# A change to a kernel

A Trainium2 kernel in raw Bass. Each change is traced through the code before it is run; then its result is given, and at the end why.

## The inputs

From the reference program:

~~~python
D_MODEL = 1024
BATCH = 1
SEQ = 256
DEPTH = 1
CHUNK = 64
D_MIX = D_MODEL
D_CONV = D_MIX // 2
CONV_K = 3
D_SSM = D_MIX - D_CONV
SSM_HEADDIM = 64
SSM_HEADS = D_SSM // SSM_HEADDIM
SSM_GROUPS = 2
SSM_STATE = 128
SSM_CONV_K = 4
D_XBC = D_SSM + 2 * SSM_GROUPS * SSM_STATE
D_IN_PROJ = 3 * D_CONV + D_SSM + D_XBC + SSM_HEADS
N_EXPERTS = 64
TOP_K = 8
N_EXPERT_GROUPS = 8
TOPK_GROUPS = 4
D_EXPERT = 256
D_SHARED = 256
ROUTED_SCALE = 2.5
EPS = 1e-6
kernel_name = "hybrid_conv_ssd_moe_adaln_block"
_drawn_inputs = setup_inputs
def setup_inputs(seed: int = 0) -> dict:
    key = jax.random.key(seed)
    ks = iter(jax.random.split(key, 32))
    L = DEPTH
    def nrm(shape, scale):
        return jax.random.normal(next(ks), shape, jnp.float32) * scale
    x = nrm((BATCH, SEQ, D_MODEL), 1.0)
    c = nrm((BATCH, D_MODEL), 1.0)
    w_ada = nrm((L, D_MODEL, 6 * D_MODEL), 0.5 * D_MODEL ** -0.5)
    b_ada = nrm((L, 6 * D_MODEL), 0.02)
    norm_mix_g = 1.0 + nrm((L, D_MODEL), 0.02)
    w_in = nrm((L, D_MODEL, D_IN_PROJ), D_MODEL ** -0.5)
    conv_a_w = nrm((L, CONV_K, D_CONV), CONV_K ** -0.5)
    ssm_conv_w = nrm((L, SSM_CONV_K, D_XBC), SSM_CONV_K ** -0.5)
    ssm_conv_b = nrm((L, D_XBC), 0.02)
    dt0 = jnp.exp(jax.random.uniform(next(ks), (L, SSM_HEADS), jnp.float32, math.log(1e-3), math.log(1e-1)))
    ssm_dt_bias = dt0 + jnp.log(-jnp.expm1(-dt0))
    ssm_a_log = jnp.log(jax.random.uniform(next(ks), (L, SSM_HEADS), jnp.float32, 1.0, 16.0))
    ssm_d = 1.0 + nrm((L, SSM_HEADS), 0.1)
    ssm_norm_g = 1.0 + nrm((L, D_SSM), 0.02)
    w_out = nrm((L, D_MIX, D_MODEL), D_MIX ** -0.5)
    norm_ffn_g = 1.0 + nrm((L, D_MODEL), 0.02)
    w_router = nrm((L, D_MODEL, N_EXPERTS), D_MODEL ** -0.5)
    router_bias = nrm((L, N_EXPERTS), 0.01)
    we_gate = nrm((L, N_EXPERTS, D_MODEL, D_EXPERT), D_MODEL ** -0.5)
    we_up = nrm((L, N_EXPERTS, D_MODEL, D_EXPERT), D_MODEL ** -0.5)
    we_down = nrm((L, N_EXPERTS, D_EXPERT, D_MODEL), D_EXPERT ** -0.5)
    ws_gate = nrm((L, D_MODEL, D_SHARED), D_MODEL ** -0.5)
    ws_up = nrm((L, D_MODEL, D_SHARED), D_MODEL ** -0.5)
    ws_down = nrm((L, D_SHARED, D_MODEL), D_SHARED ** -0.5)
    norm_final_g = 1.0 + nrm((D_MODEL,), 0.02)
    return {"x": x, "c": c, "w_ada": w_ada, "b_ada": b_ada, "norm_mix_g": norm_mix_g,
            "w_in": w_in, "conv_a_w": conv_a_w, "ssm_conv_w": ssm_conv_w, "ssm_conv_b": ssm_conv_b,
            "ssm_dt_bias": ssm_dt_bias, "ssm_a_log": ssm_a_log, "ssm_d": ssm_d, "ssm_norm_g": ssm_norm_g,
            "w_out": w_out, "norm_ffn_g": norm_ffn_g, "w_router": w_router, "router_bias": router_bias,
            "we_gate": we_gate, "we_up": we_up, "we_down": we_down,
            "ws_gate": ws_gate, "ws_up": ws_up, "ws_down": ws_down, "norm_final_g": norm_final_g}
def setup_inputs(seed=0):
    import zlib
    import numpy as np
    out = dict(_drawn_inputs(seed))
    spreads = {}
    factors = {}
    for name, (base, spread) in spreads.items():
        noise = np.random.default_rng([zlib.crc32(name.encode()), seed]).standard_normal(out[name].shape)
        drawn = base * np.exp(spread * noise) if base else spread * noise
        out[name] = __import__('jax').numpy.asarray(drawn.astype(out[name].dtype))
    for name, factor in factors.items():
        out[name] = (out[name] * factor).astype(out[name].dtype)
    return out
~~~

## The kernel

This version passes the check below. Parts that the changes do not touch are left out, as marked.

~~~python
from contextlib import ExitStack
import concourse.bass as bass
from concourse import mybir
P = 128
F32 = mybir.dt.float32
BF16 = mybir.dt.bfloat16
F32R = mybir.dt.float32r
U32 = mybir.dt.uint32
ALU = mybir.AluOpType
ACT = mybir.ActivationFunctionType
AX = mybir.AxisListType
D = 1024
KD = D // P
TT = 2
TOK = TT * P
# ... lines 16 to 23 left out
CK = 3
# ... lines 25 to 30 left out
FE = 256
FT = FE // P
# ... lines 33 to 83 left out
A, I, O, S = "ada", "in", "out", "shared"
# ... lines 85 to 101 left out
def build(nc, x, c, w_ada, b_ada, norm_mix_g, w_in, conv_a_w, ssm_conv_w, ssm_conv_b, ssm_dt_bias,
          ssm_a_log, ssm_d, ssm_norm_g, w_out, norm_ffn_g, w_router, router_bias, we_gate, we_up,
          we_down, ws_gate, ws_up, ws_down, norm_final_g, out):
    with ExitStack() as ctx:
# ... lines 106 to 159 left out
        PS = ctx.enter_context(nc.psum_tensor("PS", [P, 8, 512], F32))
# ... lines 161 to 170 left out
        CC = part(CBLK * 258).rearrange("p (b n) -> p b n", b=CBLK)
# ... lines 172 to 189 left out
        HTT = part(2 * FE).rearrange("p (b n) -> p b n", b=2)
# ... lines 191 to 196 left out
        H2P = part(2 * D).rearrange("p (t n) -> p t n", t=TT)
        SH = XTf[:, 0:TT * D].rearrange("p (t n) -> p t n", t=TT)
        H2HI = nc.alloc_sbuf_tensor_at("H2HI", [P, TT, D], F32R, offset=h2_at)
        H2LO = nc.alloc_sbuf_tensor_at("H2LO", [P, TT, D], F32R, offset=h2_at + 4 * TT * D)
# ... lines 201 to 206 left out
        ring4 = nc.alloc_sbuf_tensor_at("ring4", [P, GU + FT * D], F32, offset=hT_at)
# ... lines 208 to 286 left out
        h2_ready = sem("h2_ready")
        h2hi_ready = sem("h2hi_ready")
        h2lo_ready = sem("h2lo_ready")
# ... lines 290 to 300 left out
        shT_ps = sem("shT_ps")
        shT_ready = sem("shT_ready")
        sy_ps = sem("sy_ps")
# ... lines 304 to 314 left out
        order_ready = sem("order_ready")
# ... lines 316 to 355 left out
        def bank(b):
            return PS[:, b, :]
# ... lines 358 to 366 left out
        def down_w(s):
            return slot_mem(s)[:, GU:GU + FT * D].rearrange("p (c n) -> p c n", c=FT)
        def gu_cols(w, k, c=None):
            cols = w[:, :, k, :].rearrange("p a (n c) -> p a c n", c=FT)
# ... lines 371 to 403 left out
        def _(sp):
            def load_gate_up(s, wg, wu, done):
                sp.dma_start(slot_mem(s)[:, 0:GU // 2], wg.rearrange("(p k) n -> p (k n)", p=P)).then_inc(done, 16)
                sp.dma_start(slot_mem(s)[:, GU // 2:GU], wu.rearrange("(p k) n -> p (k n)", p=P)).then_inc(done, 16)
            def load_down(s, wd, done):
                sp.dma_start(down_w(s), wd.rearrange("(p c) n -> p c n", p=P)).then_inc(done, 16)
            sp.dma_start(ccol[:], c[0].rearrange("(p k) -> p k", p=P)).then_inc(ccol_in, 16)
            user = {}
            nin = 0
            for n, (what, j, s) in enumerate(LOADS):
                if s in user:
                    sp.wait_ge(*user[s])
                if what == A:
                    user[s] = (ada_used, j + 1) if j < 3 else (ada_acc, j - 2)
                    c0, (k0, k1) = ADA_COLS * (j // 3), ADA_K[j % 3]
                    sp.dma_start(ada_w(n), w_ada[0, :, c0:c0 + ADA_COLS].rearrange("(p k) n -> p k n", p=P)[:, k0:k1, :]
                                 ).then_inc(loaded[s], 16)
                    if j == 0:
                        sp.dma_start(X[:], x[0].rearrange("(t p) d -> p t d", p=P)).then_inc(x_in, 16)
                        sp.wait_ge(small_issued, 1)
                elif what == I:
                    nin += 1
                    user[s] = (proj_mm, 6 * nin)
                    w = LASTP if j == 3 else PIECE
                    dst = ring[:, s, 0:KD * w].rearrange("p (k n) -> p k n", k=KD)
                    src = w_in[0, :, PIECE * j:PIECE * j + w].rearrange("(k p) n -> p k n", p=P)
                    if j == 3:
                        sp.dma_start(dst[:, :, LATE:w], src[:, :, LATE:w]).then_inc(in3_late, 16)
                        sp.dma_start(dst[:, :, 0:LATE], src[:, :, 0:LATE]).then_inc(loaded[s], 16)
                    else:
                        sp.dma_start(dst, src).then_inc(loaded[s], 16)
                elif what == O:
                    user[s] = (mix_ps, 2 * TT)
                    k0, k1 = OUT_K[j]
                    sp.dma_start(ring[:, s, 0:(k1 - k0) * D].rearrange("p (k n) -> p k n", n=D),
# ... lines 439 to 445 stand in the diff
                return sp.value_load(order[0:1, q - FIXED:q - FIXED + 1], min_val=0, max_val=NE - 1)
            for q in range(FIXED):
                s = SLOT[q]
                sp.wait_ge(*user[s])
                load_gate_up(s, we_gate[0, q], we_up[0, q], gu_loaded[s])
                load_down(s, we_down[0, q], down_loaded[s])
            sp.wait_ge(order_ready, 1)
            before = None
            for q in range(FIXED, NE):
                s = SLOT[q]
                e = expert(q)
                if q >= NSLOT:
                    sp.wait_ge(gu_done, POS_OF[PROC[q - NSLOT]] + 1)
                elif s == NSLOT - 1:
                    sp.wait_ge(h2_ready, TT)
                    sp.wait_ge(sgu_ps, TT)
                elif s == slot_of(load_no(S, 0)):
                    sp.wait_ge(sgu_ps, TT)
                else:
                    sp.wait_ge(*user[s])
                load_gate_up(s, we_gate[0, e], we_up[0, e], gu_loaded[s])
                if before is not None:
# ... lines 468 to 474 stand in the diff
            load_down(SLOT[NE - 1], we_down[0, before], down_loaded[SLOT[NE - 1]])
            sp.wait_ge(order_ready, 2)
            over = sp.value_load(oflag[0:1, 0:1], min_val=0, max_val=1)
            with sp.If(over > 0):
                for r in range(2):
                    with sp.Fori(0, NE) as e:
                        sp.wait_ge(more_done, e + (NE * r + 1))
                        load_gate_up(0, we_gate[0, e], we_up[0, e], more_loaded)
                        load_down(0, we_down[0, e], more_loaded)
            with sp.Else():
                sp.nop()
            for t in range(TT):
                sp.wait_ge(out_ready, t + 1)
                sp.dma_start(out[0, t * P:(t + 1) * P, :], X[:, t, :]).then_inc(stored, 16)
            sp.wait_ge(stored, 16 * TT)
        @block.gpsimd
        def _(pool):
# ... lines 492 to 515 left out
            link(pool.memset(RT[:], 0.0))
            link(pool.tensor_copy(RT[:, :, :, 0], tokid[:].unsqueeze(2).to_broadcast([P, TT, NE])))
            link(pool.memset(XPf, 0.0))
            pool.memset(CC, 0.0).then_inc(consts, 1)
            link(pool.iota(slotsn[:], pattern=[[0, 2], [1, P // 2]], base=0, channel_multiplier=0,
                           allow_small_or_imprecise_dtypes=True))
            link(pool.iota(tokrow, pattern=[[1, TOK]], base=0, channel_multiplier=0,
                           allow_small_or_imprecise_dtypes=True))
            link(pool.iota(tierow[:], pattern=[[-1, NE]], base=0, channel_multiplier=0,
                           allow_small_or_imprecise_dtypes=True))
            link(pool.memset(tierow[:, 0:FIXED], -BIG))
            link(pool.iota(tiecol[:], pattern=[[0, 1]], base=0, channel_multiplier=-1,
                           allow_small_or_imprecise_dtypes=True))
            link(pool.memset(tiecol[0:FIXED, :], -BIG))
            link(pool.memset(capcol[:], 32.0))
            link(pool.memset(capcol[0:FIXED, :], float(ROWS_OF[FIXED - 1])))
            link(pool.memset(capcol[0:1, :], float(ROWS_OF[0])))
            link(pool.iota(idcol[:], pattern=[[0, 1]], base=1, channel_multiplier=1,
# ... lines 534 to 546 stand in the diff
                               pattern=[[0, 2], [1000, 2], [1, 32]], base=-1000 * sub,
                               channel_multiplier=0, allow_small_or_imprecise_dtypes=True))
                link(pool.iota(slotsm[:, sub, :], pattern=[[1, P]], base=-96 * sub, channel_multiplier=0,
                               allow_small_or_imprecise_dtypes=True))
                link(pool.memset(slotsm[:, sub, 96 * (1 - sub):128 - 32 * sub], -1000.0))
            pool.wait_ge(table_ready, 1)
            pool.wait_ge(order_ready, 1)
            def number(q):
                return bass.ds(pool.value_load(order[0:1, q - FIXED:q - FIXED + 1], min_val=0, max_val=NE - 1), 1)
            for i in range(len(UNITS)):
                if i:
                    pool.wait_ge(slot_ps, i)
                for u, q in enumerate(of_unit(i)):
                    if q >= FIXED:
                        pool.tensor_copy(rcur[:, :, u:u + 1], rankm[:, :, number(q)]).then_inc(cur_copied, 1)
                if i == 0:
                    pool.wait_ge(rt_ready, 3)
                for u, q in enumerate(of_unit(i)):
# ... lines 565 to 567 left out
        def _(act):
# ... lines 569 to 596 left out
            for b in range(4):
                act.copy(hT[:, 2 * b:2 * b + 2, :].rearrange("p k n -> p (k n)"), bank(2 + b)).then_inc(xnT_ready, 1)
# ... lines 599 to 643 left out
                        silu_conv(b)
                if q in (16, 17):
                    for n, v in ([(1, 0)] if q == 16 else [(2, 2), (3, 1)]):
                        act.wait_ge(decay_in, n)
                        act.activation(E[:, v, :, :], E[:, v, :, :], ACT.Exp).then_inc(decay_ready, 1)
                if q == 22:
                    act.wait_ge(yms_ready, 1)
                    act.activation(RSB[:, 0, :], RSB[:, 0, :], ACT.Sqrt).then_inc(ystd_ready, 1)
            def copy_mod_rows(rows):
                for r in rows:
                    act.wait_ge(modrow_ps, r + 1)
                    act.copy(MOD[:, 2 * D + 512 * r:2 * D + 512 * r + 512],
                             bank(r % 2)).then_inc(modrow_ready, 1)
            copy_mod_rows(range(6))
            def high_part(t):
                act.copy(H2HI[:, t, :].rearrange("p (k q) -> p k q", k=KD),
                         H2P[:, t, :].rearrange("p (q k) -> p k q", k=KD)).then_inc(h2hi_ready, 1)
# ... lines 661 to 685 stand in the diff
                act.copy(HTT[:, t, :], PS[:, 5, 0:FE]).then_inc(shT_ready, 1)
            shared_hT(0)
            shared_silu(1)
            shared_hT(1)
            def copy_xT(i, pairs):
                for j in pairs:
                    if j % 2 == 0:
                        _, w = unit_cols(i)
                        act.wait_ge(xT_ps, 4 * i + j + 1)
                        act.copy(XT[:, i % 2, 2 * j:2 * j + 2, 0:w],
                                 bank(xt_bank(4 * i + j)).rearrange("p (k n) -> p k n", k=2)[:, :, 0:w]).then_inc(xT_act, 1)
            def silu_gate(p):
                w = FE // 2 * halves(p)
                act.wait_ge(gu_done, p + 1)
                if p:
                    act.wait_ge(hid_ready, p)
                act.activation(SG[:, p % 2, 0:w], PS[:, 6, 0:w], ACT.Silu).then_inc(sg_ready, 1)
            def copy_hidT(p):
                w = FE // 2 * halves(p)
                act.wait_ge(hidT_ps, p + 1)
                act.copy(HTT[:, p % 2, 0:w], PS[:, 7, 0:w]).then_inc(hidT_ready, 1)
            def y_high(p, h):
                act.wait_ge(down_ps, parts_before(p) + h + 1)
                act.copy(y_part(YHI, p, h), bank(5)).then_inc(yhi_ready, 1)
            copy_xT(0, range(4))
            silu_gate(0)
            copy_hidT(0)
            for p in range(NPOS):
# ... lines 714 to 717 left out
                for pairs in gather_steps(p):
                    copy_xT(UNIT_OF[p] + 1, pairs)
# ... lines 720 to 725 left out
            with act.If(over > 0):
                for r in range(2):
                    with act.Fori(0, NE) as e:
                        for half in range(2):
                            act.wait_ge(more_xT_ps, e * 2 + (2 * NE * r + half + 1))
                            act.copy(XTf[:, 512 * half:512 * half + 512], bank(4)).then_inc(more_xT, 1)
# ... lines 732 to 734 left out
                        act.copy(HTT[:, 0, :], PS[:, 7, 0:FE]).then_inc(more_hidT, 1)
                        for half in range(2):
                            act.wait_ge(more_down_ps, e * 2 + (2 * NE * r + half + 1))
                            act.copy(YHI[:, 512 * half:512 * half + 512], bank(5)).then_inc(more_yhi, 1)
# ... lines 739 to 746 left out
        def _(dve):
            counts = {}
            def signal(ins, s):
                ins.then_inc(s, 1)
                counts[id(s)] = counts.get(id(s), 0) + 1
                return counts[id(s)]
            def link(ins, s=None):
                s = dve_step if s is None else s
                dve.wait_ge(s, signal(ins, s))
            def ada(j):
# ... lines 757 to 761 left out
                for k in range(k0, k1):
                    ins = dve.scalar_tensor_tensor(out=dst, in0=w[:, k - k0, :], scalar=ccol[:, k:k + 1], in1=dst,
# ... lines 764 to 770 left out
            dve.tensor_copy(mod1, bank(1)).then_inc(mod1_ready, 1)
# ... lines 772 to 778 left out
            for k in range(0, KD, 2):
                ins = dve.tensor_scalar(hT[:, k, :], hT[:, k, :], AB1[:, k:k + 1], AB1[:, KD + k:KD + k + 1],
                                        ALU.mult, ALU.add)
                signal(ins, h1_ready)
# ... lines 783 to 822 left out
            def gated_conv(b):
                dve.wait_ge(proj_evac, max(evac[4 + b], evac[8 + b], evac[b]))
                cc = CC[:, b, CK - 1:CK - 1 + TOK]
                link(dve.tensor_tensor(cc, cc, CU[:, b, :], ALU.mult))
# ... lines 827 to 831 left out
                signal(dve.tensor_tensor(YC[:, b, :], YC[:, b, :], CB[:, b, :], ALU.mult), ya_ready)
# ... lines 833 to 843 left out
            link(dve.tensor_tensor(csv[:, 3 * NH:4 * NH], csv[:, 2 * NH:3 * NH], csv[:, 0:NH], ALU.subtract), cs_ready)
# ... lines 845 to 848 left out
            for t in range(TT):
                signal(dve.tensor_tensor(DTX[:, t, :].rearrange("p (h n) -> p h n", h=NH),
                                         bank(t).rearrange("p (h n) -> p h n", h=NH),
                                         dt_[:, t * NH:(t + 1) * NH].unsqueeze(2).to_broadcast([P, NH, HD]),
                                         ALU.mult), dtx_ready)
            for t in range(TT):
                dve.wait_ge(csrow_ps, t + 1)
                for v in ([0] if t == 0 else [2, 1]):
                    for h in range(NH):
                        src = PS[:, h // 4, (h % 4) * P:(h % 4) * P + P]
                        if v != 1:
                            ins = dve.tensor_scalar(E[:, v, h, :], src, csv[:, t * NH + h:t * NH + h + 1], 0.0,
                                                    ALU.subtract, ALU.min)
# ... lines 862 to 866 left out
                        signal(ins, decay_in)
                dve.wait_ge(decay_in, 1 + 2 * t)
                signal(dve.memset(small[:, 10:11], 0.0), csrow_used)
            dve.wait_ge(cb_ps, 1)
            for g in range(NG):
                for v in range(3):
                    src = PS[:, g, v * P:(v + 1) * P]
                    if v != 1:
                        ins = dve.tensor_tensor(CBT[:, v, g, :], src, tri[:], ALU.mult)
                    else:
                        ins = dve.tensor_copy(CBT[:, v, g, :], src)
                    signal(ins, cb_used)
            dve.wait_ge(cb_used, 3 * NG)
            dve.wait_ge(decay_ready, 3)
            for v in range(3):
                for g in range(NG):
                    e = E[:, v, HPG * g:HPG * g + HPG, :]
                    signal(dve.tensor_tensor(e, e, CBT[:, v, g, :].unsqueeze(1).to_broadcast([P, HPG, P]),
# ... lines 885 to 888 left out
            for b in range(CBLK):
                src = PS[:, b // 2, (b % 2) * TOK:(b % 2) * TOK + TOK]
                signal(dve.scalar_tensor_tensor(out=YC[:, CBLK + b, :], in0=XC[:, b, :], scalar=dskip[:, b:b + 1],
# ... lines 892 to 902 left out
            for b in range(CBLK):
                signal(dve.scalar_tensor_tensor(out=YC[:, CBLK + b, :], in0=YC[:, CBLK + b, :],
# ... lines 905 to 911 left out
            for t in range(TT):
                for h in range(2):
                    r = 2 * t + h
                    cols = slice(512 * h, 512 * h + 512)
                    dve.wait_ge(mix_ps, r + 1)
                    link(dve.tensor_tensor(T1[:, t, cols], bank(2 + r), MOD[:, 2 * D + 512 * h:2 * D + 512 * h + 512],
                                           ALU.mult))
                    link(dve.tensor_tensor(X[:, t, cols], X[:, t, cols], T1[:, t, cols], ALU.add), x2_ready)
                if t == 0:
                    dve.wait_ge(gains_in, 16 * 3)
                    dve.wait_ge(modrow_ready, 6)
                    link(dve.scalar_tensor_tensor(out=MOD[:, 4 * D:5 * D], in0=MOD[:, 4 * D:5 * D], scalar=1.0, in1=gffn[:],
                                                  op0=ALU.add, op1=ALU.mult))
                link(dve.tensor_tensor(T1[:, t, :], X[:, t, :], MOD[:, 4 * D:5 * D], ALU.mult))
                dve.wait_ge(ss_ready, TT + t + 1)
                link(dve.tensor_scalar(small[:, 2 + t:3 + t], small[:, t:t + 1], 1.0 / D, EPS, ALU.mult, ALU.add),
                     ms_ready)
                dve.wait_ge(std_ready, t + 2)
# ... lines 930 to 935 stand in the diff
            for t in range(TT):
                for g in range(NGR):
                    n = signal(dve.max(top8[:, t, g, :], sel[:, t, 8 * g:8 * g + 8]), dve_step)
            dve.wait_ge(dve_step, n)
            link(dve.tensor_tensor(gs, top8[:, :, :, 0], top8[:, :, :, 1], ALU.add))
            for t in range(TT):
                link(dve.max(g8[:, t, :], gs[:, t, :]))
            link(dve.memset(g8[:, :, TOPG:NGR], -2e30))
            for t in range(TT):
                link(dve.match_replace(out=grank[:, t, :], in_to_replace=g8[:, t, :], in_values=gs[:, t, :], imm_value=1e30))
            link(dve.tensor_scalar(grank, grank, 1e30, -2e30, ALU.is_lt, ALU.mult))
            link(dve.tensor_tensor(msel.rearrange("p t (g j) -> p t g j", g=NGR),
                                   sel.rearrange("p t (g j) -> p t g j", g=NGR),
                                   grank.unsqueeze(3).to_broadcast([P, TT, NGR, NE // NGR]), ALU.add))
            def shared_hidden(t):
                dve.wait_ge(ssg_ready, t + 1)
                signal(dve.tensor_tensor(HID[:, t, :], SG[:, t, :], PS[:, 6 - 2 * t, FE:2 * FE], ALU.mult), shid_ready)
# ... lines 953 to 988 left out
            def sort_experts():
# ... lines 990 to 1000 left out
                signal(dve.tensor_scalar(pick[0:NE, 0:NE - FIXED], rankof[0:NE, :], rank, None, ALU.is_equal), sort_in)
                link(dve.tensor_scalar(rankm[:], PS[:, 7, 0:W64].rearrange("p (t e) -> p t e", t=TT), 1.0, None,
                                       ALU.add))
                signal(dve.tensor_copy(ncol, counts_col), ranks_read)
                dve.wait_ge(order_ps, 1)
                link(dve.tensor_scalar(order[0:1, :], PS[0:1, 2, 0:NE - FIXED], -1.0, None, ALU.add), order_ready)
# ... lines 1007 to 1015 left out
            def overflow_known():
                dve.wait_ge(order_ps, 2)
                link(dve.tensor_scalar(oflag[0:1, :], PS[0:1, 7, PICK_COL:PICK_COL + 1], 0.5, None, ALU.is_gt),
                     order_ready)
            def copy_xT(i, pairs):
                for j in pairs:
                    if j % 2 == 1:
                        _, w = unit_cols(i)
                        dve.wait_ge(xT_ps, 4 * i + j + 1)
                        dve.tensor_copy(XT[:, i % 2, 2 * j:2 * j + 2, 0:w],
                                        bank(xt_bank(4 * i + j)).rearrange("p (k n) -> p k n", k=2)[:, :, 0:w]
                                        ).then_inc(xT_dve, 1)
            def hidden(p):
                w = FE // 2 * halves(p)
                dve.wait_ge(sg_ready, p + 1)
                dve.scalar_tensor_tensor(out=HID[:, p % 2, 0:w], in0=SG[:, p % 2, 0:w], scalar=gate[:, p:p + 1],
                                         in1=PS[:, 6, w:2 * w], op0=ALU.mult, op1=ALU.mult).then_inc(hid_ready, 1)
            def scatter_matrix(p):
                dve.tensor_scalar(SCAT[:, p % 2, :], tokrow, tokf[:, p:p + 1], None,
                                  ALU.is_equal).then_inc(scat_ready, 1)
            def y_low(p, h):
                dve.wait_ge(yhi_ready, parts_before(p) + h + 1)
# ... lines 1038 to 1043 stand in the diff
            link(dve.tensor_tensor(gates, score, maskf, ALU.mult))
            link(dve.tensor_reduce(grank[:, :, 0:1], gates, AX.X, ALU.add))
            link(dve.reciprocal(grank[:, :, 0:1], grank[:, :, 0:1]))
# ... lines 1047 to 1052 stand in the diff
                if part_no < 2:
# ... lines 1054 to 1060 stand in the diff
            gather_matrix(1)
            one_hots(1)
            for p in range(NPOS):
                i, place = UNIT_OF[p], p - FIRST_POS[UNIT_OF[p]]
                if place == 0:
                    dve.wait_ge(slot_ready, 2 * (i + 1))
                if p + 1 < NPOS:
                    if UNIT_OF[p + 1] > i:
                        dve.wait_ge(slot_ready, 2 * (i + 2))
                    hidden(p + 1)
                if place == 0 and i + 1 < len(UNITS):
                    decode(i + 1)
                for part_no, pairs in enumerate(gather_steps(p)):
                    copy_xT(i + 1, pairs)
                    if part_no == 0:
                        scatter_matrix(p)
                if place == 1 and i + 2 < len(UNITS):
# ... lines 1078 to 1082 left out
            with dve.If(over > 0):
# ... lines 1084 to 1086 left out
                for t in range(TT):
                    dve.tensor_tensor(rankm[:, t, :], rankm[:, t, :], PS[:, 7, 0:NE], ALU.subtract).then_inc(more_cap, 1)
                dve.wait_ge(more_cap, 1 + TT)
                dve.memset(small[:, 13:14], 0.0).then_inc(more_done, 1)
                for r in range(2):
# ... lines 1092 to 1094 left out
                    with dve.Fori(0, NE) as e:
# ... lines 1096 to 1111 left out
                        for half in range(2):
                            cols = slice(512 * half, 512 * half + 512)
                            dve.wait_ge(more_yhi, e * 2 + (2 * NE * r + half + 1))
                            dve.tensor_tensor(YLO[:, cols], bank(5), YHI[:, cols].bitcast(F32),
                                              ALU.subtract).then_inc(more_ylo, 1)
# ... lines 1117 to 1134 left out
        def _(pe):
# ... lines 1136 to 1204 left out
            def cs_rows(t):
# ... lines 1206 to 1209 left out
                for half in range(2):
                    m = pe.matmul(bank(half), ones[:], AB[:, t, 4 * half:4 * half + 4, :], start=True, stop=True)
# ... lines 1212 to 1253 left out
            def mod_rows(r):
# ... lines 1255 to 1258 left out
                pe.matmul(bank(r % 2), ones[:], MOD[:, c0:c0 + 512], start=True, stop=True).then_inc(modrow_ps, 1)
# ... lines 1260 to 1262 left out
            def h2_transposes(t):
                pe.wait_ge(x2_ready, 2 * t + 2)
                pe.wait_ge(h2_ready, t + 1)
                for k in range(KD):
                    m = pe.transpose(PS[:, 2 + 2 * t + k // 4, (k % 4) * P:(k % 4) * P + P],
                                     H2P[:, t, k:D:KD], ident[:])
# ... lines 1269 to 1280 left out
            for t in range(TT):
                for h in range(2):
                    for place, k in enumerate(OUT_ORDER):
# ... lines 1284 to 1288 left out
                        m = pe.matmul(bank(2 + 2 * t + h), YC[:, k, t * P:(t + 1) * P],
                                      w[:, k - OUT_K[j][0], 512 * h:512 * h + 512],
                                      start=(place == 0), stop=(place == KD - 1))
                    m.then_inc(mix_ps, 1)
                    if (t, h) == (1, 0):
                        for r in range(4, 6):
                            mod_rows(r)
            ns = load_no(S, 0)
            def shared_gate_up(t, ks):
                for k in ks:
                    m = pe.matmul(bank(6 - 2 * t).rearrange("p (a c n) -> p a c n", a=2, c=FT), hT[:, k, t * P:(t + 1) * P],
                                  gu_cols(gu_w(slot_of(ns)), k), start=(k == 0), stop=(k == KD - 1))
                if ks[-1] == KD - 1:
                    m.then_inc(sgu_ps, 1)
            def shared_hidden_transposes(t):
                pe.wait_ge(shid_ready, t + 1)
                if t:
                    pe.wait_ge(shT_ready, t)
# ... lines 1307 to 1319 stand in the diff
                pe.wait_ge(rt_copied, staged(i))
                if i:
                    pe.wait_ge(slot_ready, 2 * i)
                us = of_unit(i)
                for place in range(len(UNITS[i])):
                    qs = EXPERTS[FIRST_POS[i] + place]
                    for q in qs:
                        u = us.index(q)
                        for t in range(TT):
                            m = pe.matmul(PS[:, 7, SLOT_COL + place * NCOL:SLOT_COL + (place + 1) * NCOL],
                                          onehot[:, t, u, :], RT[:, t, q, :] if q < FIXED else rtcur[:, t, u, :],
                                          start=(q == qs[0] and t == 0), stop=(q == qs[-1] and t == TT - 1))
                m.then_inc(slot_ps, 1)
            def gather(i, pairs):
                for j in pairs:
                    _, w = unit_cols(i)
                    n = 4 * i + j
                    if j == 0:
                        pe.wait_ge(gmat_ready, 2 * sum(len(of_unit(u)) for u in range(i + 1)))
                        pe.wait_ge(h2hi_ready, TT)
                        pe.wait_ge(h2lo_ready, TT)
                    last = max([m for m in range(n) if xt_bank(m) == xt_bank(n)], default=None)
                    if last is not None:
                        pe.wait_ge(xT_dve if last % 2 else xT_act, last // 2 + 1)
                    for half in range(2):
                        k = 2 * j + half
                        for t in range(TT):
                            for part_no, h2 in enumerate((H2HI, H2LO)):
                                m = pe.matmul(PS[:, xt_bank(n), 256 * half:256 * half + w], h2[:, t, k * P:(k + 1) * P],
                                              G[:, i % 2, t, 0:w], start=(t == 0 and part_no == 0),
                                              stop=(t == TT - 1 and part_no == 1))
                    m.then_inc(xT_ps, 1)
            def gate_up(p):
                i = UNIT_OF[p]
                c0, c1 = cols_of(p)
                xt = XT[:, i % 2, :, c0:c1]
                pe.wait_ge(xT_act, 2 * (i + 1))
                pe.wait_ge(xT_dve, 2 * (i + 1))
                for q in EXPERTS[p]:
                    pe.wait_ge(gu_loaded[SLOT[q]], 32 * USE[q])
                w = [gu_w(SLOT[q]) for q in EXPERTS[p]]
                for k in range(KD):
                    if KIND[p] == WIDE:
                        m = pe.matmul(bank(6).rearrange("p (a c n) -> p a c n", a=2, c=FT), xt[:, k, :], gu_cols(w[0], k),
                                      start=(k == 0), stop=(k == KD - 1))
                    elif KIND[p] == MIXED:
                        for r0, r1, u in ((0, 32, 0), (32, 64, 0), (64, 96, 0), (96, 128, 1)):
                            m = pe.matmul(PS[r0:r1, 6, :].rearrange("p (a c n) -> p a c n", a=2, c=FT),
                                          xt[:, k, r0:r1], gu_cols(w[u], k), start=(k == 0), stop=(k == KD - 1))
                    elif KIND[p] == NARROW:
                        for c in range(2):
                            m = pe.matmul(PS[64 * c:64 * c + 64, 6, 0:FE].rearrange("p (a n) -> p a n", a=2),
                                          xt[:, k, :], gu_cols(w[0], k, c), start=(k == 0),
                                          stop=(k == KD - 1))
                    else:
                        for g in range(4):
                            c, sub = g // 2, g % 2
                            m = pe.matmul(PS[32 * g:32 * g + 32, 6, 0:FE].rearrange("p (a n) -> p a n", a=2),
                                          xt[:, k, 32 * sub:32 * sub + 32], gu_cols(w[sub], k, c),
                                          start=(k == 0), stop=(k == KD - 1))
                m.then_inc(gu_done, 1)
            def hidden_transposes(p):
                pe.wait_ge(hid_ready, p + 1)
                for cc in range(halves(p)):
                    m = pe.transpose(PS[:, 7, cc * P:(cc + 1) * P], HID[:, p % 2, cc * P:(cc + 1) * P], ident[:])
                m.then_inc(hidT_ps, 1)
            def down(p, half):
# ... lines 1387 to 1392 left out
                for cc in range(FT):
                    if KIND[p] == WIDE:
                        m = pe.matmul(bank(5), HTT[:, p % 2, cc * P:(cc + 1) * P],
                                      w[0][:, cc, 512 * half:512 * half + 512], start=(cc == 0), stop=(cc == FT - 1))
                    elif KIND[p] == MIXED:
                        for r0, r1, u in ((0, 32, 0), (32, 64, 0), (64, 96, 0), (96, 128, 1)):
                            m = pe.matmul(PS[r0:r1, 5, :], HTT[:, p % 2, cc * P + r0:cc * P + r1],
                                          w[u][:, cc, 512 * half:512 * half + 512], start=(cc == 0),
                                          stop=(cc == FT - 1))
                    elif KIND[p] == NARROW:
                        for c in range(2):
                            m = pe.matmul(PS[64 * c:64 * c + 64, 5, :], HTT[:, p % 2, 64 * cc:64 * cc + 64],
                                          w[0][:, cc, 512 * c:512 * c + 512], start=(cc == 0), stop=(cc == FT - 1))
                    else:
                        for g in range(4):
                            c, sub = g // 2, g % 2
                            m = pe.matmul(PS[32 * g:32 * g + 32, 5, :],
                                          HTT[:, p % 2, 64 * cc + 32 * sub:64 * cc + 32 * sub + 32],
                                          w[sub][:, cc, 512 * c:512 * c + 512], start=(cc == 0), stop=(cc == FT - 1))
                m.then_inc(down_ps, 1)
            def add_up(p):
                pe.wait_ge(ylo_ready, parts_before(p + 1))
                pe.wait_ge(scat_ready, p + 1)
                for t in range(TT):
                    for y in (YHI, YLO):
                        for c in range(2):
                            if halves(p) == 2:
                                m = pe.matmul(bank(2 * t + c), SCAT[:, p % 2, t * P:(t + 1) * P],
                                              y_part(y, p, c), start=False, stop=True,
                                              skip_group_check=True)
                            else:
                                m = pe.matmul(bank(2 * t + c), SCAT[64 * c:64 * c + 64, p % 2, t * P:(t + 1) * P],
                                              y[64 * c:64 * c + 64, 0:512], start=False, stop=True,
                                              skip_group_check=True)
                m.then_inc(summed, 1)
            h2_transposes(0)
            for r in range(6, 8):
                mod_rows(r)
            pe.wait_ge(gains_in, 16 * 3)
            logits(0)
# ... lines 1433 to 1441 stand in the diff
            pe.matmul(PS[:, 7, 0:NE], trib[:], maskb[:, 0, :], start=True, stop=True)
            pe.matmul(PS[:, 7, NE:2 * NE], trib[:], maskb[:, 1, :], start=True, stop=False)
            pe.matmul(PS[:, 7, NE:2 * NE], onesb[:], maskb[:, 0, :], start=False, stop=True)
            pe.matmul(PS[:, 7, 2 * NE:3 * NE], onesb[:], maskb[:, 0, :], start=True, stop=False)
            pe.matmul(PS[:, 7, 2 * NE:3 * NE], onesb[:], maskb[:, 1, :], start=False, stop=True)
# ... lines 1447 to 1475 stand in the diff
                i, place = UNIT_OF[p], p - FIRST_POS[UNIT_OF[p]]
                early, late = gather_steps(p)
                if p + 1 < NPOS:
                    gate_up(p + 1)
                if place == 0 and i + 1 < len(UNITS):
                    pe.wait_ge(hidT_ready, p + 1)
                    slot_values(i + 1)
                gather(i + 1, early)
                if p and not halves(p) > halves(p - 1):
                    add_up(p - 1)
                gather(i + 1, late)
                down(p, 0)
                if p and halves(p) > halves(p - 1):
                    add_up(p - 1)
                if place == 0 and i + 1 < len(UNITS):
                    pe.wait_ge(slot_ready, 2 * (i + 2))
                if p + 1 < NPOS:
# ... lines 1493 to 1497 left out
            with pe.If(over > 0):
                pe.wait_ge(more_cap, 1)
                pe.matmul(PS[:, 7, 0:NE], capb[0:NE, :], ident[0:NE, 0:NE], start=True, stop=True).then_inc(more_cap_ps, 1)
                for r in range(2):
                    with pe.Fori(0, NE) as e:
# ... lines 1503 to 1507 left out
                        for half in range(2):
                            if half:
                                pe.wait_ge(more_xT, e * 2 + (2 * NE * r + 1))
                            for place in range(4):
                                k = 4 * half + place
                                for t in range(TT):
                                    for part_no, h2 in enumerate((H2HI, H2LO)):
# ... lines 1515 to 1520 left out
                        for k in range(KD):
                            m = pe.matmul(bank(6).rearrange("p (a c n) -> p a c n", a=2, c=FT), XTf[:, k * P:(k + 1) * P],
# ... lines 1523 to 1525 left out
                        for cc in range(FT):
                            m = pe.transpose(PS[:, 7, cc * P:(cc + 1) * P], HID[:, 0, cc * P:(cc + 1) * P], ident[:])
                        m.then_inc(more_hidT_ps, 1)
                        pe.wait_ge(more_hidT, e + (NE * r + 1))
                        for half in range(2):
                            if half:
                                pe.wait_ge(more_ylo, e * 2 + (2 * NE * r + 1))
                            for cc in range(FT):
                                m = pe.matmul(bank(5), HTT[:, 0, cc * P:(cc + 1) * P],
                                              down_w(0)[:, cc, 512 * half:512 * half + 512], start=(cc == 0),
                                              stop=(cc == FT - 1))
# ... lines 1537 to 1539 left out
                        for t in range(TT):
                            for y in (YHI, YLO):
                                for c in range(2):
                                    m = pe.matmul(bank(2 * t + c), SCAT[:, 0, t * P:(t + 1) * P],
# ... lines 1544 to 1569 left out
~~~

## The check

Each version is built for the chip and then run in the instruction-level simulator with its race detector on. The run must end, and the outputs must be finite and agree with the reference within bounds. A version can fail by a data race, a semaphore race, a deadlock, NaN or inf, wrong values, a read of memory that it has not written, or a refusal by the build. The simulator fills memory that was never written with NaN and refuses most reads of bytes that still belong to an earlier tile. The race detector takes semaphore waits and drains, with what follows from them, as order. Queue order serves between TensorE's matmuls and transposes, except in the row-tile case below; on another engine it does not order a compute instruction's write after an earlier compute instruction's read, whatever the distance. It also counts as data races, when nothing orders them, two engines on one PSUM bank and 32-partition quadrant, reads included; two matmuls from different row tiles of one tiling mode into one bank and quadrant; and two Pool instructions in which different Q7 cores both read or both write the same 16 partitions, the cores being counted from each operand's start partition. A wait on an engine's compute instruction covers its earlier compute instructions. Most reads of SBUF or PSUM bytes last written under another tensor's name are refused, padding included.

## Change 1, to the kernel above

~~~diff
--- before.py
+++ after.py
@@ -439,7 +439,7 @@
                                  w_out[0, k0 * P:k1 * P, :].rearrange("(k p) n -> p k n", p=P)
                                  ).then_inc(loaded[s], 16)
                 else:
-                    user[s] = (sy_ps, TT)
+                    user[s] = (sy_ps, 2 * TT)
                     load_gate_up(s, ws_gate[0], ws_up[0], loaded[s])
                     load_down(s, ws_down[0], loaded[s])
             def expert(q):
@@ -468,7 +468,7 @@
                     if q - 1 >= NSLOT:
                         sp.wait_ge(down_ps, parts_before(POS_OF[PROC[q - 1 - NSLOT]] + 1))
                     elif SLOT[q - 1] == slot_of(load_no(S, 0)):
-                        sp.wait_ge(sy_ps, TT)
+                        sp.wait_ge(sy_ps, 2 * TT)
                     load_down(SLOT[q - 1], we_down[0, before], down_loaded[SLOT[q - 1]])
                 before = e
             sp.wait_ge(down_ps, parts_before(POS_OF[PROC[NE - 1 - NSLOT]] + 1))
@@ -534,13 +534,6 @@
                            allow_small_or_imprecise_dtypes=True))
             for n, rank in enumerate(RANK):
                 pool.memset(rankof[:, n:n + 1], float(rank)).then_inc(sort_consts, 1)
-            for t in range(TT):
-                pool.wait_ge(h2_ready, t + 1)
-                pool.wait_ge(h2hi_ready, t + 1)
-                pool.tensor_tensor(H2LO[:, t, :].rearrange("p (k q) -> p k q", k=KD),
-                                   H2P[:, t, :].rearrange("p (q k) -> p k q", k=KD),
-                                   H2HI[:, t, :].rearrange("p (k q) -> p k q", k=KD).bitcast(F32),
-                                   ALU.subtract).then_inc(h2lo_ready, 1)
             pool.wait_ge(logit_ps, TT)
             for sub in range(2):
                 link(pool.iota(slotsp[:, sub, :].rearrange("p (c s n) -> p c s n", c=2, s=2),
@@ -661,25 +654,27 @@
             def shared_silu(t):
                 act.wait_ge(sgu_ps, t + 1)
                 act.activation(SG[:, t, :], PS[:, 6 - 2 * t, 0:FE], ACT.Silu).then_inc(ssg_ready, 1)
-            for t in range(TT):
+            def second_norm(t):
                 act.wait_ge(x2_ready, 2 * t + 2)
                 act.activation(DTX[:, 0:2, :].rearrange("p t n -> p (t n)"), X[:, t, :], ACT.Square,
                                accum_out=small[:, t:t + 1]).then_inc(ss_ready, 1)
                 act.wait_ge(ms_ready, t + 2)
                 act.activation(small[:, 4 + t:5 + t], small[:, 2 + t:3 + t], ACT.Sqrt).then_inc(std_ready, 1)
-                if t == 1:
-                    copy_mod_rows(range(6, 8))
-                act.wait_ge(h2_ready, t + 1)
+            def h2T(t):
                 act.wait_ge(h2T_ps, t + 1)
                 act.copy(hT[:, 0:4, t * P:(t + 1) * P], PS[:, 2 + 2 * t, :].rearrange("p (k n) -> p k n", k=4))
                 act.copy(hT[:, 4:8, t * P:(t + 1) * P],
                          PS[:, 3 + 2 * t, :].rearrange("p (k n) -> p k n", k=4)).then_inc(h2T_ready, 1)
-                if t == 0:
-                    high_part(0)
+            second_norm(0)
+            h2T(0)
+            second_norm(1)
+            high_part(0)
+            h2T(1)
             act.wait_ge(logit_ps, TT)
             act.activation(score, PS[:, 7, 0:TT * NE].rearrange("p (t e) -> p t e", t=TT),
                            ACT.Sigmoid).then_inc(score_ready, 1)
             high_part(1)
+            copy_mod_rows(range(6, 8))
             shared_silu(0)
             def shared_hT(t):
                 act.wait_ge(shT_ps, t + 1)
@@ -930,6 +925,13 @@
                 link(dve.reciprocal(small[:, 8 + t:9 + t], small[:, 4 + t:5 + t]))
                 link(dve.scalar_tensor_tensor(out=H2P[:, t, :], in0=T1[:, t, :], scalar=small[:, 8 + t:9 + t],
                                               in1=MOD[:, 3 * D:4 * D], op0=ALU.mult, op1=ALU.add), h2_ready)
+            def low_part(t):
+                dve.wait_ge(h2hi_ready, t + 1)
+                signal(dve.tensor_tensor(H2LO[:, t, :].rearrange("p (k q) -> p k q", k=KD),
+                                         H2P[:, t, :].rearrange("p (q k) -> p k q", k=KD),
+                                         H2HI[:, t, :].rearrange("p (k q) -> p k q", k=KD).bitcast(F32),
+                                         ALU.subtract), h2lo_ready)
+            low_part(0)
             dve.wait_ge(score_ready, 1)
             link(dve.tensor_tensor(sel, score, rbias[:].unsqueeze(1).to_broadcast([P, TT, NE]), ALU.add))
             n = 0
@@ -1038,6 +1040,7 @@
                 dve.tensor_tensor(y_part(YLO, p, h), bank(5), y_part(YHI, p, h).bitcast(F32),
                                   ALU.subtract).then_inc(ylo_ready, 1)
             sort_experts()
+            low_part(1)
             shared_hidden(1)
             gather_matrix(0)
             overflow_flag()
@@ -1047,6 +1050,7 @@
             for t in range(TT):
                 link(dve.tensor_scalar(gates[:, t, :], gates[:, t, :], grank[:, t, 0:1], ROUTED_SCALE,
                                        ALU.mult, ALU.mult))
+            copy_xT(0, range(4))
             for part_no in range(3):
                 rt = RT[:, :, :, 1 + part_no]
                 link(dve.tensor_copy(rt, gates), rt_ready)
@@ -1054,7 +1058,6 @@
                     link(dve.tensor_tensor(gates, gates, rt, ALU.subtract))
             one_hots(0)
             overflow_known()
-            copy_xT(0, range(4))
             decode(0)
             dve.wait_ge(slot_ready, 2)
             hidden(0)
@@ -1307,13 +1310,12 @@
                 for cc in range(FT):
                     m = pe.transpose(PS[:, 5, cc * P:(cc + 1) * P], HID[:, t, cc * P:(cc + 1) * P], ident[:])
                 m.then_inc(shT_ps, 1)
-            def shared_down(t):
+            def shared_down(t, h):
                 pe.wait_ge(shT_ready, t + 1)
                 w = down_w(slot_of(ns))
-                for h in range(2):
-                    for cc in range(FT):
-                        m = pe.matmul(bank(2 * t + h), HTT[:, t, cc * P:(cc + 1) * P], w[:, cc, 512 * h:512 * h + 512],
-                                      start=(cc == 0), stop=(cc == FT - 1))
+                for cc in range(FT):
+                    m = pe.matmul(bank(2 * t + h), HTT[:, t, cc * P:(cc + 1) * P], w[:, cc, 512 * h:512 * h + 512],
+                                  start=(cc == 0), stop=(cc == FT - 1))
                 m.then_inc(sy_ps, 1)
             def slot_values(i):
                 pe.wait_ge(onehot_ready, 2 * sum(len(of_unit(j)) for j in range(i + 1)))
@@ -1433,9 +1435,9 @@
             pe.wait_ge(loaded[slot_of(ns)], loaded_count(ns))
             shared_gate_up(0, range(0, 1))
             h2_transposes(1)
-            shared_gate_up(0, range(1, 3))
+            shared_gate_up(0, range(1, 2))
             logits(1)
-            shared_gate_up(0, range(3, KD))
+            shared_gate_up(0, range(2, KD))
             shared_gate_up(1, range(0, 1))
             pe.wait_ge(mask_ready, 1)
             pe.wait_ge(score_ready, 1)
@@ -1447,29 +1449,27 @@
             pe.matmul(PS[0:NE, 7, 3 * NE:3 * NE + 2], maskb[:, 0, :], onesb[:, 0:2], start=True, stop=False)
             pe.matmul(PS[0:NE, 7, 3 * NE:3 * NE + 2], maskb[:, 1, :], onesb[:, 0:2], start=False,
                       stop=True).then_inc(rank_ps, 1)
-            shared_gate_up(1, range(1, 3))
+            shared_gate_up(1, range(1, 2))
             pe.wait_ge(sort_in, 1)
             pe.matmul(PS[0:1, 2, 0:NE - FIXED], idcol[0:NE, :], pick[0:NE, 0:NE - FIXED], start=True,
                       stop=True).then_inc(order_ps, 1)
-            shared_gate_up(1, range(3, KD))
+            shared_gate_up(1, range(2, KD))
             shared_hidden_transposes(0)
             pe.wait_ge(modrow_ready, 8)
-            shared_down(0)
+            shared_down(0, 0)
             shared_hidden_transposes(1)
             pe.wait_ge(shid_ready, TT)
-            gather(0, range(0, 1))
-            pe.wait_ge(shT_ready, TT)
-            pe.wait_ge(order_ready, 1)
-            gather(0, range(1, 3))
+            gather(0, range(4))
+            gate_up(0)
             pe.wait_ge(sort_in, 2)
             pe.matmul(PS[0:1, 7, PICK_COL:PICK_COL + 1], idcol[0:NE, :], pick[0:NE, NE - FIXED:NE - FIXED + 1], start=True,
                       stop=True).then_inc(order_ps, 1)
-            gather(0, range(3, 4))
+            shared_down(0, 1)
             pe.wait_ge(rt_ready, 3)
             pe.wait_ge(order_ready, 2)
             slot_values(0)
-            gate_up(0)
-            shared_down(1)
+            shared_down(1, 0)
+            shared_down(1, 1)
             pe.wait_ge(slot_ready, 2)
             hidden_transposes(0)
             for p in range(NPOS):
~~~

### Trace

1. Hunks in order.
 - SP: `user[s]` and the later wait for the shared slot go from `sy_ps, TT` to `sy_ps, 2 * TT`.
 - Pool: its two H2LO subtractions go, with waits on `h2_ready` and `h2hi_ready`.
 - ACT: the norm loop becomes `second_norm`/`h2T`. `high_part(0)` moves behind `second_norm(1)`, `copy_mod_rows(range(6, 8))` moves behind `high_part(1)`, and a `h2_ready` wait goes.
 - DVE: `low_part(t)` is added after the norm loop and after `sort_experts()`. `copy_xT(0, …)` moves ahead of the RT parts.
 - PE: `shared_down(t, h)` signals per half. `shared_gate_up` splits move. `gather(0, …)` becomes one call, `gate_up(0)` comes earlier, and waits on `shT_ready, TT` and `order_ready, 1` go.

2. `sy_ps` count. The calls are (0,0), (0,1), (1,0), (1,1), and each does `m.then_inc(sy_ps, 1)`, giving 1 to 4. Both printed SP waits ask for 4, and only the fourth completion gives it. Each call reads `w[:, cc, 512 * h:…]` for cc 0 and 1, so the slot's down part is reusable exactly at 4.

3. Is `low_part` legal? It is a VectorE `tensor_tensor` with SBUF operands of 128 partitions, fp32 in and F32R out, under the same names as Pool used. Both inputs start at partition 0, so the Trainium skill's VectorE warning about inputs in different quadrants does not apply.

4. Ordering of `low_part`. H2P is written by DVE through `link(..., h2_ready)`, so DVE has waited on it. H2HI comes from ACT, and `h2hi_ready` reaches 1 and 2 from `high_part(0)` and `(1)`. H2LO gets increments 1 and 2, and `gather` waits `h2lo_ready, TT`. Pool no longer increments it, so the total stays 2.

5. Does `low_part(0)` deadlock? It needs `high_part(0)`, behind `second_norm(1)`, which needs `x2_ready` 4 and `ms_ready` 3. Both come from the DVE loop, which ends before `low_part(0)`. `h2T(0)` needs `h2T_ps` 1, and PE needs `x2_ready` 2 and `h2_ready` 1 from the t=0 trip. No cycle. `low_part(1)` needs `high_part(1)` after `logit_ps` 2, and PE's logits do not wait for H2LO.

6. Removed ACT wait on `h2_ready`. `high_part(0)` reads H2P[0] after `h2T_ps` 1, and PE waits `h2_ready, t + 1` before those transposes. The order follows transitively, and likewise for t=1.

7. Removed Pool waits. Next comes `pool.wait_ge(logit_ps, TT)`, then writes to `slotsp` and `slotsm`. `logits(1)` follows `h2_transposes(1)` on PE, which waited `h2_ready` 2. Only `h2hi_ready` 2 is no longer implied. Do those tables lie on H2 bytes? In the earlier form Pool's own H2 reads had no link before the first of these writes, so an overlap of that write with H2 bytes would already have been a reported race.

8. Mod rows 6 and 7. ACT copies banks 0 and 1 after `high_part(1)`. PE issues `mod_rows(6)` and `(7)` right after `h2_transposes(0)`. PE then waits `modrow_ready, 8` before `shared_down(0, 0)` writes bank 0, and `shared_down(0, 1)` on bank 1 is later still. The copy precedes `shared_silu(0)`, which feeds `shid_ready` 1, and needs nothing later from PE.

9. `shared_gate_up` splits: k = 0, then 1, then 2 to 7 for each t. All eight k run once, start is at 0, and `sgu_ps` rises at k=7. The bank 2 pick matmul still follows `sort_in` 1.

10. Removed `order_ready, 1`. Bank 2 is read by DVE into `order` within `sort_experts()`. `gather` at j=0 waits `h2lo_ready` 2, whose increment is on `low_part(1)`, behind `sort_experts()` on DVE. A wait on an engine's compute instruction covers its earlier compute instructions, so that read is ordered before any gather write.

11. Removed `shT_ready, TT`. ACT's `shared_hT(1)` reads bank 5 into HTT[:, 1]. Does a gather write bank 5 meanwhile? `gather` writes `xt_bank(n)`, whose definition is left out. Its own waits are `gmat_ready`, `h2hi_ready`, `h2lo_ready` and the copy of an earlier use of the same bank. None implies `shT_ready` 2 for the first use of a bank. If one of n=0..3 maps to bank 5, this is a race. The later-unit code shows `gather(i + 1, early)` before `add_up(p - 1)`, whose `ylo_ready` wait covers the bank 5 readers of part p-1. A gather in bank 5 there would have no printed guard, so later units point away from bank 5, and the overflow path uses bank 4. The first unit stays undecided; the old position of the wait is a warning. HTT[:, 1] itself is guarded: `shared_down(1, h)` waits `shT_ready, 2`.

12. Gather copies. DVE's `copy_xT(0)` waits `xT_ps` 2 and 4, and ACT's waits 1 and 3. PE reaches these after `shid_ready` 2 and `gmat_ready`, whose producers precede `copy_xT` on DVE. Nothing in gather waits for `rt_ready`, so moving the copy ahead of RT makes no cycle.

13. `gate_up(0)` before `order_ps` 2. It waits `xT_act` 2, `xT_dve` 2 and expert loads. Of `order_ready`, SP's loads need at most 1, already given by `sort_experts()`; their `sgu_ps` 2 comes earlier on PE. DVE's `overflow_known()` waits `order_ps` 2 after its copies, so PE advances. Bank 6 was last read by shared silu and hidden for t=0, and `shid_ready` covers both.

14. Later buffers. Banks 2 and 3 are overwritten by `shared_down(1, h)` after `gate_up(0)` saw all copies, so a gather there is drained. HTT[:, 0] is rewritten by `copy_hidT(0)` after `hidT_ps` 1, behind `shared_down(0, 1)` in PE order. HID[:, 0] is rewritten after `sg_ready` 1, which follows `gu_done` and so the shared transposes. `slot_values(0)` still waits `rt_ready` 3 and `order_ready` 2.

15. Weighing. No printed line gives a deadlock, a wrong count or a missing write. The one open place is the bank 5 read of step 11, where a failure would be a PSUM race. The riskiest access that closes is the next PE write over bank 2, closed by `pe.wait_ge(h2lo_ready, TT)`. The forecast is a pass, with real doubt over bank 5.

Verdict before the run: it passes the check (chance of passing: 60 in 100).

### Result

The version failed with a data race.

~~~text
PsumBankConflict: PSUM bank conflict (core 0): PE WRITE(PS) and the earlier Activation READ(PS) both use PSUM bank 5, partitions 0-31, and nothing orders them: the earlier instruction is Activation instruction #91 and engine PE is only synchronized with Activation instructions through #90.
Prior Instruction I-3448 : ACT TensorCopy wait:S[shT_ps]>=2 out=[dt.float32@arena_set+5376:[[13352, 128], [1, 256]]] in=[dt.float32@PS_set+2560:[[4096, 128], [1, 256]]]  update:S[shT_ready]++1
Current Instruction I-5689 :  PE Matmult out=[dt.float32@PS_set+2560:[[4096, 128], [1, 256]]] in=[dt.float32r@G_53_set:[[1024, 128], [1, 256]], dt.float32r@H2HI_49_set+256:[[2048, 128], [1, 128]]] start_tensor_calc=True stop_tensor_calc=False tile_size=(128, 128) tile_position=(0, 0) 
~~~

## Trying a fix

Step 11 found it: ACT #91 (I-3448) is `shared_hT(1)` reading bank 5 on `shT_ps` 2. PE's I-5689 writes PS column 2560 = 5 × 512 from `H2HI` column 256, so k = 2, j = 1. The repair restores `shT_ready, TT` between j = 0 and j = 1.

~~~diff
--- before.py
+++ after.py
@@ -1460,5 +1460,7 @@
             shared_hidden_transposes(1)
             pe.wait_ge(shid_ready, TT)
-            gather(0, range(4))
+            gather(0, range(0, 1))
+            pe.wait_ge(shT_ready, TT)
+            gather(0, range(1, 4))
             gate_up(0)
             pe.wait_ge(sort_in, 2)
~~~

`shT_ready` 2 is the increment of ACT #91 itself, so bank 5 is drained before j = 1 writes it. No cycle arises: ACT needs only `shT_ps` 2, raised earlier on PE. The piece j = 0 kept this place in the passing version. Bank 2 stays ordered through `h2lo_ready` 2. The remaining risk is a second fault in the moved copies or left-out memory overlaps; no printed line shows one. Chance of passing: 88 in 100.

The patched version passed the check.

The run confirms that the restored wait orders PE behind ACT's bank 5 read and that the check finds no other fault; the patched version was not run on a chip. The patch cures the fault. It gives up the single `gather(0, range(4))` call and any overlap of j=1 with ACT's second copy. The wait could also stand before j=0, which would hold that piece back too.

## Why change 1 failed

The rule is on the Trainium skill's PSUM page: two engines that access one bank and quadrant at once raise `PSUM_COLLISION`, and the reader gets wrong data, so a chip run that overlaps would be harmed (not run).

Before the change, `pe.wait_ge(shT_ready, TT)` between gather j=0 and j=1 supplied the order. The wait inside `shared_hidden_transposes(1)` asks only for `shT_ready` 1, the first of ACT's two copies.

The trace in hindsight. Step 11 asked the right question, named the right removed wait and left the first unit undecided. Its remark "so later units point away from bank 5" rests on the lack of a printed guard in the later-unit code. `xt_bank` takes the running number `4 * i + j`, so the first unit may use other banks than later units, and the remark proves nothing about the first unit's bank.

The printed diff gave strong evidence: the old code put j=0 alone first, then `pe.wait_ge(shT_ready, TT)` and the `order_ready` wait, then `gather(0, range(1, 3))`. `shared_down(1, h)` carries its own `shT_ready` wait, so HTT needed no extra one. What was left for the removed wait to guard was bank 5, the source of `shared_hT`. Step 15 then forecast a pass with that read still open. Step 10's closing of bank 2 agrees with the patched version, which also lacks `order_ready, 1` there.

To carry over. When a change deletes a wait, list every access that the wait ordered, reads included. For each, find another wait or a drain that orders it before a later conflicting access, which in PSUM includes any access by another engine to the same bank and quadrant. Where the target bank is not printed and no such wait is found, the case stays open; a wait that no other operand needs is evidence of such a bank.
